# A change to a kernel

A Trainium2 kernel in Tile for eight cores. Each change is traced through the code before it is run; then its result is given, and at the end why.

## The inputs

From the reference program:

~~~python
D_MODEL = 2048
BATCH = 1
SEQ = 512
DEPTH = 1
D_MIX = D_MODEL
GDN_DK = 128
GDN_DV = 128
GDN_HEADS = (D_MIX // 2) // GDN_DV
GDN_CHUNK = 64
CONV_K = 5
HGRN_DK = 128
HGRN_DV = 128
HGRN_HEADS = (D_MIX - GDN_HEADS * GDN_DV) // HGRN_DV
HGRN_CHUNK = 32
D_FF = -(-8 * D_MODEL // (3 * 256)) * 256
NORM_EPS = 1e-6
GA_QK = GDN_HEADS * GDN_DK
GA_V = GDN_HEADS * GDN_DV
GDN_CONV_CH = 2 * GA_QK + GA_V
HB_K = HGRN_HEADS * HGRN_DK
HB_V = HGRN_HEADS * HGRN_DV
SPLIT_SIZES = (GDN_CONV_CH, GA_V, 2 * GDN_HEADS, 2 * GDN_HEADS, HB_K, 2 * HB_K, HB_V, HB_V)
D_IN = GDN_CONV_CH + GA_V + 4 * GDN_HEADS + 3 * HB_K + 2 * HB_V
kernel_name = "hybrid_gdn_hgrn2_parallel_bidir_block"
_drawn_inputs = setup_float32
def setup_float32(seed: int = 0) -> dict:
    key = jax.random.key(0)
    ks = jax.random.split(key, 16)
    f32 = jnp.float32
    nrm = lambda k, shape, fan_in: jax.random.normal(k, shape, f32) * fan_in ** -0.5
    gain = lambda k, shape: 1.0 + 0.02 * jax.random.normal(k, shape, f32)
    dt = jnp.exp(jax.random.uniform(ks[5], (DEPTH, 2, GDN_HEADS), f32,
                                    np.log(1e-3).astype(np.float32), np.log(0.1).astype(np.float32)))
    return {
        "x": jax.random.normal(ks[0], (BATCH, SEQ, D_MODEL), f32),
        "norm1_w": gain(ks[1], (DEPTH, D_MODEL)),
        "w_in": nrm(ks[2], (DEPTH, D_MODEL, D_IN), D_MODEL),
        "conv_w": nrm(ks[3], (DEPTH, CONV_K, GDN_CONV_CH), CONV_K),
        "gdn_a_log": jnp.log(jax.random.uniform(ks[4], (DEPTH, 2, GDN_HEADS), f32, 1.0, 16.0)),
        "gdn_dt_bias": dt + jnp.log(-jnp.expm1(-dt)),
        "gdn_norm_w": gain(ks[6], (DEPTH, GDN_DV)),
        "hgrn_lb_logits": 0.1 * jax.random.normal(ks[7], (DEPTH + 1, 2, HB_K), f32),
        "hgrn_norm_w": gain(ks[8], (DEPTH, HGRN_DV)),
        "w_out": nrm(ks[9], (DEPTH, D_MIX, D_MODEL), D_MIX),
        "norm2_w": gain(ks[10], (DEPTH, D_MODEL)),
        "w_gate": nrm(ks[11], (DEPTH, D_MODEL, D_FF), D_MODEL),
        "w_up": nrm(ks[12], (DEPTH, D_MODEL, D_FF), D_MODEL),
        "w_down": nrm(ks[13], (DEPTH, D_FF, D_MODEL), D_FF),
        "norm_f_w": gain(ks[14], (D_MODEL,)),
    }
def setup_float32(seed=0):
    import zlib
    import numpy as np
    out = dict(_drawn_inputs(seed))
    spreads = {}
    factors = {'norm1_w': 3.558,
     'gdn_norm_w': 6.728,
     'hgrn_lb_logits': 21.883,
     'hgrn_norm_w': 58.236,
     'norm2_w': 11.806,
     'norm_f_w': 7.734}
    for name, (base, spread) in spreads.items():
        noise = np.random.default_rng([zlib.crc32(name.encode()), seed]).standard_normal(out[name].shape)
        drawn = base * np.exp(spread * noise) if base else spread * noise
        out[name] = __import__('jax').numpy.asarray(drawn.astype(out[name].dtype))
    for name, factor in factors.items():
        out[name] = (out[name] * factor).astype(out[name].dtype)
    return out
def setup_inputs():
    return {k: jnp.asarray(v).astype(jnp.bfloat16) for k, v in setup_float32(0).items()}
~~~

## The kernel

This version passes the check below. Parts that the changes do not touch are left out, as marked.

~~~python
import concourse.bass as bass
from concourse import mybir
BF = mybir.dt.bfloat16
F32 = mybir.dt.float32
U8 = mybir.dt.uint8
ALU = mybir.AluOpType
AF = mybir.ActivationFunctionType
AX = mybir.AxisListType
SH = ("core_a", "core_b", "hbm")
RG = [list(range(8))]
EPS = 1e-6
NEG = -1.0e30
def input_shard_spec():
    return {
        "w_out": (None, None, SH),
        "w_gate": (None, None, SH),
        "w_up": (None, None, SH),
        "w_down": (None, SH, None),
        "norm2_w": (None, SH),
        "norm_f_w": (SH,),
    }
def allgather(tc, out, in_, stream=None):
    with tc.collective(replica_groups=RG, shared_outs=[out], sems=1, stream=stream) as cc:
        (recv,) = cc.sems
        inc = cc.remote_dma_broadcast_einops(out, in_, remote_sem=recv, repeat="R p f -> S p R f")
        cc.wait_inc(recv, inc, acquire=[out])
def alltoall(tc, out, in_, stream=None):
    with tc.collective(replica_groups=RG, shared_outs=[out], sems=1, stream=stream) as cc:
        (recv,) = cc.sems
        inc = cc.remote_dma_broadcast_einops(out, in_, remote_sem=recv, rearrange="R p S f -> S p R f")
        cc.wait_inc(recv, inc, acquire=[out])
def kernel(tc, ins, outs):
    nc = tc.nc
    V, S, G, T, Q = nc.vector, nc.scalar, nc.gpsimd, nc.tensor, nc.sync
    from contextlib import ExitStack
    with ExitStack() as es:
        cp = es.enter_context(tc.sbuf_pool(name="cp", bufs=1))
        wk = es.enter_context(tc.sbuf_pool(name="wk", bufs=2))
        pp = es.enter_context(tc.psum_pool(name="pp", bufs=1))
        def mm():
            return pp.tile([128, 512], F32, tag="mm", bufs=4, name="mm")
        def sc(dt=F32):
            return pp.tile([128, 512 if dt == F32 else 1024], dt, tag="sc", bufs=4, name="sc")
        spid = Q.partition_id()
        gpid = G.partition_id()
        vpid = V.partition_id()
        mhalf = cp.tile([128, 4], F32, name="mhalf")
        V.memset(mhalf[:], -0.5)
        def rsq(out, in_, scale, eps):
            V.tensor_scalar(out=out, in0=in_, scalar1=scale, scalar2=eps, op0=ALU.mult, op1=ALU.add)
            G.tensor_tensor(out=out, in0=out, in1=mhalf[:, 0:out.shape[1]], op=ALU.pow)
        x = ins["x"]
        win = ins["w_in"]
        xs = [cp.tile([128, 4, 512], BF, name=f"xs{q}", tag=f"xs{q}") for q in range(4)]
        wA = cp.tile([128, 16, 3, 128], BF, name="wA", tag="wA")
        wB = cp.tile([128, 16, 5, 128], BF, name="wB", tag="wB")
        wZ = cp.tile([128, 16, 128], BF, name="wZ", tag="wZ")
        wba = cp.tile([128, 16, 32], BF, name="wba")
        def wsrc(base, n, k0, k1):
            a = win[0, k0 * 128:k1 * 128, bass.ds(base + spid * 128, (n - 1) * 1024 + 128)]
            return a
        def load_cols(dst, base, g, k0, k1):
            Q.dma_start(out=dst, in_=win[0, k0 * 128:k1 * 128, bass.ds(spid * 128 + (base + g * 1024), 128)]
                        .rearrange("(k p) c -> p k c", p=128))
        for q in range(4):
            Q.dma_start(out=xs[q][:],
                        in_=x[0, :, q * 512:(q + 1) * 512].rearrange("(c p) d -> p c d", p=128))
            for g in range(3):
                load_cols(wA[:, q * 4:q * 4 + 4, g, :], 0, g, q * 4, q * 4 + 4)
        Q.dma_start(out=wba[:], in_=win[0, :, 4096:4128].rearrange("(k p) c -> p k c", p=128))
        for g in (1, 2, 0, 3):
            load_cols(wB[:, :, g, :], 4128, g, 0, 16)
        load_cols(wZ[:], 0, 3, 0, 16)
        load_cols(wB[:, :, 4, :], 4128, 4, 0, 16)
        wo = cp.tile([128, 16, 256], BF, name="wo")
        for h in range(2):
            Q.dma_start(out=wo[:, h * 8:h * 8 + 8, :],
                        in_=ins["w_out"][0, h * 1024:(h + 1) * 1024, :].rearrange("(k p) c -> p k c", p=128))
        xsh = cp.tile([128, 4, 256], BF, name="xsh")
        Q.dma_start(out=xsh[:], in_=x[0, :, bass.ds(spid * 256, 256)].rearrange("(c p) d -> p c d", p=128))
        wg = cp.tile([128, 16, 640], BF, name="wg", tag="wg")
        for h in range(4):
            Q.dma_start(out=wg[:, h * 4:h * 4 + 4, :], in_=ins["w_gate"][0, h * 512:h * 512 + 512, 0:640].rearrange("(k p) c -> p k c", p=128))
        wdt = []
        def load_wd():
            wdt.append(cp.tile([128, 3, 2048], BF, name="wd0", tag="wA"))
            wdt.append(cp.tile([128, 3, 2048], BF, name="wd1", tag="nCT"))
            for k in range(5):
                Q.dma_start(out=wdt[k // 3][:, k % 3, :], in_=ins["w_down"][0, k * 128:(k + 1) * 128, :])
            Q.dma_start(out=wdt[1][0:64, 2, :], in_=ins["w_down"][0, 640:704, :])
        prow = cp.tile([64, 128], BF, name="prow")
        G.memset(prow[:], 0.0)
        G.dma_start(out=prow[0:16, :], in_=ins["norm1_w"][0, :].rearrange("(k c) -> k c", c=128))
        for t in range(5):
            G.dma_start(out=prow[18 + 3 * t:21 + 3 * t, :],
                        in_=ins["conv_w"][0, t, :].rearrange("(g h c) -> h g c", g=3, c=128)[bass.ds(gpid, 1), :, :])
        for l in range(2):
            G.dma_start(out=prow[33 + 2 * l:35 + 2 * l, :],
                        in_=ins["hgrn_lb_logits"][l, :, :].rearrange("d (h c) -> h d c", c=128)[bass.ds(gpid, 1), :, :])
        G.dma_start(out=prow[16:18, :], in_=ins["norm2_w"][0, :].rearrange("(k c) -> k c", c=128))
        G.dma_start(out=prow[37:38, :], in_=ins["gdn_norm_w"][0:1, :])
        G.dma_start(out=prow[38:39, :], in_=ins["hgrn_norm_w"][0:1, :])
        adt = cp.tile([128, 2, 2], BF, name="adt")
        G.dma_start(out=adt[:, 0, :], in_=ins["gdn_a_log"][0, :, bass.ds(gpid, 1)].rearrange("d o -> o d").broadcast_to([128, 2]))
        G.dma_start(out=adt[:, 1, :], in_=ins["gdn_dt_bias"][0, :, bass.ds(gpid, 1)].rearrange("d o -> o d").broadcast_to([128, 2]))
        nfw = cp.tile([128, 256], BF, name="nfw")
        G.dma_start(out=nfw[:], in_=ins["norm_f_w"][:].rearrange("(o c) -> o c", o=1).broadcast_to([128, 256]))
        idf = cp.tile([128, 128], F32, name="idf")
        V.memset(idf[:], 1.0)
        G.affine_select(out=idf[:], in_=idf[:], pattern=[[1, 128]], compare_op=ALU.is_equal, fill=0.0, base=0, channel_multiplier=-1)
        idb = cp.tile([128, 128], BF, name="idb")
        V.tensor_copy(idb[:], idf[:])
        onesf = cp.tile([128, 128], F32, name="onesf")
        V.memset(onesf[:], 1.0)
        onesb = cp.tile([128, 128], BF, name="onesb")
        V.memset(onesb[:], 1.0)
        ones128 = cp.tile([128, 128], BF, name="ones128")
        V.memset(ones128[:], 128.0)
        tri = cp.tile([128, 2, 128], F32, name="tri")
        G.affine_select(out=tri[:, 0, :], in_=onesf[:], pattern=[[1, 128]], compare_op=ALU.is_ge, fill=0.0, base=0, channel_multiplier=-1)
        G.affine_select(out=tri[:, 1, :], in_=onesf[:], pattern=[[-1, 128]], compare_op=ALU.is_ge, fill=0.0, base=0, channel_multiplier=1)
        nmask = cp.tile([128, 2, 128], F32, name="nmask")
        V.tensor_scalar(out=nmask[:], in0=tri[:], scalar1=-NEG, scalar2=NEG, op0=ALU.mult, op1=ALU.add)
        lev = cp.tile([128, 7, 128], BF, name="lev")
        levu = cp.tile([128, 7, 128], U8, name="levu")
        blk = cp.tile([128, 7, 128], F32, name="blk", tag="xs1")
# ... lines 127 to 132 left out
        V.tensor_tensor(out=lev[:, 0, :], in0=blk[:, 0, :], in1=idf[:], op=ALU.subtract)
        V.tensor_tensor(out=lev[:, 1:7, :], in0=blk[:, 1:7, :], in1=blk[:, 0:6, :], op=ALU.subtract)
        V.tensor_copy(levu[:], lev[:])
        pT_ps = sc(BF)
        T.transpose(pT_ps[:, 0:64], prow[:], idb[0:64, 0:64])
        pT = cp.tile([128, 64], F32, name="pT")
        V.tensor_copy(pT[:], pT_ps[:, 0:64])
        n1 = pT[:, 0:16]
        n2 = pT[:, 16:18]
        gnw = pT[:, 37:38]
        hnw = pT[:, 38:39]
        dg = cp.tile([128, 15, 128], BF, name="dg", tag="W")
        for i in range(15):
            G.tensor_scalar(out=dg[:, i, :], in0=idb[:], scalar1=pT[:, 18 + i:19 + i], scalar2=None, op0=ALU.mult)
        lb = cp.tile([128, 2], F32, name="lb")
        V.tensor_tensor(out=lb[:], in0=pT[:, 33:35], in1=pT[:, 35:37], op=ALU.subtract)
        S.activation(out=lb[:], in_=lb[:], func=AF.Sigmoid)
        lb1 = cp.tile([128, 2], F32, name="lb1")
        V.tensor_scalar(out=lb1[:], in0=lb[:], scalar1=-1.0, scalar2=1.0, op0=ALU.mult, op1=ALU.add)
        dtb = cp.tile([128, 2], F32, name="dtb")
        V.tensor_copy(dtb[:], adt[:, 1, :])
        hT = cp.tile([128, 16, 512], BF, name="hT", tag="hT")
        ssp = cp.tile([128, 4, 4], F32, name="ssp")
        pq = [mm() for _ in range(3)]
        for q in range(4):
            for c in range(4):
                junk = wk.tile([128, 512], BF, name="junk", tag="b1", bufs=2)
                S.activation(out=junk[:], in_=xs[q][:, c, :], func=AF.Square, accum_out=ssp[:, c, q:q + 1])
            for kk in range(2):
                tp = sc(BF)
                for k2 in range(2):
                    k = q * 4 + kk * 2 + k2
                    for c in range(4):
                        T.transpose(tp[:, k2 * 512 + c * 128:k2 * 512 + (c + 1) * 128], xs[q][:, c, (kk * 2 + k2) * 128:(kk * 2 + k2 + 1) * 128], idb[:])
                    V.tensor_scalar(out=hT[:, k, :], in0=tp[:, k2 * 512:(k2 + 1) * 512], scalar1=n1[:, k:k + 1], scalar2=None, op0=ALU.mult)
            for g in (1, 0, 2):
                for k in range(q * 4, q * 4 + 4):
                    T.matmul(pq[g][:], wA[:, k, g, :], hT[:, k, :], start=(k == 0), stop=(k == 15))
        rst = cp.tile([128, 4], F32, name="rst")
        V.tensor_reduce(out=rst[:], in_=ssp[:], axis=AX.X, op=ALU.add)
        rsq(rst[:], rst[:], 1.0 / 2048, EPS)
        def rowbcast(cols, n):
            ps = sc()
            for c in range(n):
                T.matmul(ps[:, c * 128:(c + 1) * 128], cols[:, c:c + 1].broadcast_to([128, 128]), idf[:], start=True, stop=True)
            return ps
        rbp = rowbcast(rst, 4)
        rb = cp.tile([128, 512], F32, name="rb")
        V.tensor_copy(rb[:], rbp[:])
        bap = sc()
        for c in range(4):
            for k in range(16):
                T.matmul(bap[:, c * 32:c * 32 + 32], hT[:, k, c * 128:(c + 1) * 128], wba[:, k, :], start=(k == 0), stop=(k == 15))
        ba = cp.tile([128, 4, 32], F32, name="ba")
        V.tensor_tensor(out=ba[:], in0=bap[:, 0:128].rearrange("p (c n) -> p c n", n=32), in1=rst[:].unsqueeze(2).broadcast_to([128, 4, 32]), op=ALU.mult)
        bar = cp.tile([128, 4, 4], F32, name="bar")
        V.tensor_copy(bar[:], ba[:].rearrange("p c (t h) -> p t h c", h=8)[:, :, bass.ds(vpid, 1), :].rearrange("p t o c -> p t (o c)"))
        beta = cp.tile([128, 2, 4], F32, name="beta")
        S.activation(out=beta[:], in_=bar[:, 0:2, :], func=AF.Sigmoid)
        qkvp = cp.tile([128, 3, 516], BF, name="qkvp", tag="qkvp")
        V.memset(qkvp[:, :, 0:2], 0.0)
        V.memset(qkvp[:, :, 514:516], 0.0)
        qs = cp.tile([128, 3, 512], BF, name="qs")
        for g in (1, 0, 2):
            V.tensor_tensor(out=qkvp[:, g, 2:514], in0=pq[g][:], in1=rb[:], op=ALU.mult)
            cps = sc()
            for t in range(5):
                T.matmul(cps[:], dg[:, t * 3 + g, :], qkvp[:, g, t:t + 512], start=(t == 0), stop=(t == 4))
            sg = wk.tile([128, 512], F32, name="sg", tag="f2", bufs=2)
            S.activation(out=sg[:], in_=cps[:], func=AF.Sigmoid)
            V.tensor_tensor(out=qs[:, g, :], in0=cps[:], in1=sg[:], op=ALU.mult)
        ar = cp.tile([128, 2, 4], F32, name="ar")
        V.tensor_tensor(out=ar[:], in0=bar[:, 2:4, :], in1=dtb[:].unsqueeze(2).broadcast_to([128, 2, 4]), op=ALU.add)
        ab = cp.tile([128, 2, 4], F32, name="ab")
        V.scalar_tensor_tensor(out=ab[:], in0=ar[:], scalar=-1.0, in1=ar[:], op0=ALU.mult, op1=ALU.max)
        S.activation(out=ab[:], in_=ab[:], func=AF.Sigmoid)
        S.activation(out=ab[:], in_=ab[:], func=AF.Ln)
        nea = cp.tile([128, 2], F32, name="nea")
        S.activation(out=nea[:], in_=adt[:, 0, :], func=AF.Exp)
        V.tensor_scalar(out=nea[:], in0=nea[:], scalar1=-1.0, scalar2=None, op0=ALU.mult)
        gg = cp.tile([128, 2, 4], F32, name="gg")
        V.scalar_tensor_tensor(out=gg[:], in0=ar[:], scalar=0.0, in1=ab[:], op0=ALU.max, op1=ALU.subtract)
        V.tensor_tensor(out=gg[:], in0=gg[:], in1=nea[:].unsqueeze(2).broadcast_to([128, 2, 4]), op=ALU.mult)
        Gcp = sc()
        for d in range(2):
            T.matmul(Gcp[:, d * 4:d * 4 + 4], tri[:, d, :], gg[:, d, :], start=True, stop=True)
        Gc = cp.tile([128, 2, 4], F32, name="Gc")
        V.tensor_copy(Gc[:], Gcp[:, 0:8].rearrange("p (d c) -> p d c", d=2))
        DT = cp.tile([128, 2, 4, 128], F32, name="DT", tag="xs1")
        gbe = cp.tile([128, 2, 512], F32, name="gbe", tag="xs0")
        GT = cp.tile([128, 2, 4], F32, name="GT")
# ... lines 224 to 232 left out
        S.activation(out=DT[:], in_=DT[:], func=AF.Exp)
        gam = cp.tile([128, 2, 4], F32, name="gam")
        S.activation(out=gam[:], in_=Gc[:], func=AF.Exp)
        egt = cp.tile([128, 2, 4], F32, name="egt")
        V.tensor_tensor(out=egt[:], in0=GT[:], in1=Gc[:], op=ALU.subtract)
        S.activation(out=egt[:], in_=egt[:], func=AF.Exp)
        gl = cp.tile([128, 2, 4], F32, name="gl")
        S.activation(out=gl[:], in_=GT[:], func=AF.Exp)
        qkn = cp.tile([128, 2, 512], BF, name="qkn")
        for g in (1, 0):
            sq = wk.tile([128, 512], BF, name="sq", tag="b1", bufs=2)
            V.tensor_tensor(out=sq[:], in0=qs[:, g, :], in1=qs[:, g, :], op=ALU.mult)
            sp = sc()
            rq = wk.tile([128, 4], F32, name="rq", tag="rq")
# ... lines 247 to 255 left out
        kt = cp.tile([128, 4, 128], BF, name="kt")
        vt = cp.tile([128, 4, 128], BF, name="vt")
        S.copy(out=kt[:], in_=kvt_ps[:, 0:512].rearrange("p (c e) -> p c e", c=4))
        S.copy(out=vt[:], in_=kvt_ps[:, 512:1024].rearrange("p (c e) -> p c e", c=4))
        gk = cp.tile([128, 2, 4, 128], BF, name="gk", tag="gk")
        kd = cp.tile([128, 2, 4, 128], BF, name="kd", tag="kd")
# ... lines 262 to 268 left out
        Lt = cp.tile([128, 2, 4, 128], BF, name="Lt", tag="Lt")
# ... lines 270 to 272 left out
        nCT = cp.tile([128, 7, 2, 4, 128], BF, name="nCT", tag="nCT")
        nlev = cp.tile([128, 7, 128], BF, name="nlev")
        V.tensor_scalar(out=nlev[:], in0=lev[:], scalar1=-1.0, scalar2=None, op0=ALU.mult)
# ... lines 276 to 282 left out
        AqT = cp.tile([128, 2, 4, 128], BF, name="AqT")
        qd = cp.tile([128, 2, 4, 128], BF, name="qd", tag="qd")
# ... lines 285 to 287 left out
        X = cp.tile([128, 2, 4, 128], BF, name="X", tag="X")
        Y = cp.tile([128, 2, 4, 128], BF, name="Y")
# ... lines 290 to 295 left out
        for i in range(1, 7):
            m = 2 ** i
            nb = 128 // (2 * m)
            for d in range(2):
# ... lines 300 to 302 left out
                tt = wk.tile([128, 4, 128], BF, name="tt", tag="tt", bufs=3)
# ... lines 304 to 319 left out
        nWT = cp.tile([128, 2, 4, 128], BF, name="nWT")
        for d in range(2):
            wp = sc()
            for c in range(4):
                T.matmul(wp[:, c * 128:(c + 1) * 128], gk[:, d, c, :], Y[:, d, c, :], start=True, stop=True)
            S.activation(out=nWT[:, d], in_=wp[:].rearrange("p (c r) -> p c r", c=4), func=AF.Copy, scale=-1.0)
        Wv = cp.tile([128, 2, 4, 128], BF, name="Wv")
        Sb = cp.tile([128, 2, 4, 128], BF, name="Sb")
        Sf = cp.tile([128, 2, 4, 128], F32, name="Sf", tag="xs2")
        for step in range(4):
            for d in range(2):
                c = step if d == 0 else 3 - step
                cn = c + 1 if d == 0 else c - 1
                wps = sc()
                T.matmul(wps[:, 0:128], Y[:, d, c, :], vt[:, c, :], start=True, stop=(step == 0))
                if step > 0:
                    T.matmul(wps[:, 0:128], nWT[:, d, c, :], Sb[:, d, c, :], start=False, stop=True)
                S.activation(out=Wv[:, d, c, :], in_=wps[:, 0:128], func=AF.Copy, scale=beta[:, d, c:c + 1])
                if step < 3:
                    T.matmul(wps[:, 128:256], kd[:, d, c, :], Wv[:, d, c, :], start=True, stop=True)
                    if step == 0:
                        V.tensor_copy(Sf[:, d, cn, :], wps[:, 128:256])
                    else:
                        V.scalar_tensor_tensor(out=Sf[:, d, cn, :], in0=Sf[:, d, c, :], scalar=gl[:, d, c:c + 1], in1=wps[:, 128:256], op0=ALU.mult, op1=ALU.add)
                    V.tensor_copy(Sb[:, d, cn, :], Sf[:, d, cn, :])
        oA = sc()
        for c in range(4):
            ops = []
            for d in range(2):
                ops.append((Wv[:, d, c, :], AqT[:, d, c, :]))
                if not ((d == 0 and c == 0) or (d == 1 and c == 3)):
                    ops.append((Sb[:, d, c, :], qd[:, d, c, :]))
            for n, (l, r) in enumerate(ops):
                T.matmul(oA[:, c * 128:(c + 1) * 128], l, r, start=(n == 0), stop=(n == len(ops) - 1))
        def proj(w):
            ps = mm()
            for k in range(16):
                T.matmul(ps[:], w(k), hT[:, k, :], start=(k == 0), stop=(k == 15))
            return ps
        def evac(ps, name, dt=F32):
            t = cp.tile([128, 512], dt, name=name) if dt == BF else wk.tile([128, 512], dt, name=name, tag="f1", bufs=4)
            V.tensor_tensor(out=t[:], in0=ps[:], in1=rb[:], op=ALU.mult)
            return t
        ft = cp.tile([128, 2, 512], F32, name="ft", tag="xs3")
        for d in range(2):
            fr = evac(proj(lambda k, d=d: wB[:, k, 1 + d, :]), f"fr{d}")
            S.activation(out=fr[:], in_=fr[:], func=AF.Sigmoid)
            V.tensor_scalar(out=ft[:, d, :], in0=fr[:], scalar1=lb1[:, d:d + 1], scalar2=lb[:, d:d + 1], op0=ALU.mult, op1=ALU.add)
        qr = evac(proj(lambda k: wB[:, k, 0, :]), "qr")
        qsg = wk.tile([128, 512], F32, name="qsg", tag="f2", bufs=2)
        S.activation(out=qsg[:], in_=qr[:], func=AF.Sigmoid)
        qh = cp.tile([128, 512], BF, name="qh")
        G.tensor_tensor(out=qh[:], in0=qr[:], in1=qsg[:], op=ALU.mult)
        iT = evac(proj(lambda k: wB[:, k, 3, :]), "iT", BF)
        zr = evac(proj(lambda k: wZ[:, k, :]), "zr")
        gr = evac(proj(lambda k: wB[:, k, 4, :]), "gr")
        zsg = wk.tile([128, 512], F32, name="zsg", tag="f2", bufs=2)
        S.activation(out=zsg[:], in_=zr[:], func=AF.Sigmoid)
        zs = cp.tile([128, 512], F32, name="zs")
        V.scalar_tensor_tensor(out=zs[:], in0=zr[:], scalar=gnw, in1=zsg[:], op0=ALU.mult, op1=ALU.mult)
        gs = cp.tile([128, 512], F32, name="gs")
        S.activation(out=gs[:], in_=gr[:], func=AF.Sigmoid)
        G.tensor_scalar(out=gs[:], in0=gs[:], scalar1=hnw, scalar2=None, op0=ALU.mult)
        W = cp.tile([128, 4, 512], BF, name="W", tag="W")
        V.tensor_scalar(out=W[:, 0, :], in0=ft[:, 0, :], scalar1=-1.0, scalar2=1.0, op0=ALU.mult, op1=ALU.add)
        V.tensor_scalar(out=W[:, 3, :], in0=ft[:, 1, :], scalar1=-1.0, scalar2=1.0, op0=ALU.mult, op1=ALU.add)
        kfb = cp.tile([128, 512], BF, name="kfb")
        G.tensor_tensor(out=kfb[:], in0=W[:, 0, :], in1=W[:, 3, :], op=ALU.add)
        V.tensor_tensor(out=W[:, 2, :], in0=qh[:], in1=ft[:, 0, :], op=ALU.mult)
        V.tensor_tensor(out=W[:, 1, :], in0=qh[:], in1=ft[:, 1, :], op=ALU.mult)
        tot = [ft]
        for i in range(7):
            n = 512 >> (i + 1)
            t = cp.tile([128, 2, n], F32, name=f"tot{i}", tag="qkvp" if i == 0 else f"tot{i}")
# ... lines 394 to 396 left out
        AT = cp.tile([128, 4, 128], BF, name="AT")
# ... lines 398 to 401 left out
        V.tensor_tensor(out=AT[:], in0=lp[:].rearrange("p (c r) -> p c r", c=4), in1=idf[:].unsqueeze(1).broadcast_to([128, 4, 128]), op=ALU.mult)
        for i in range(7):
            m = 2 ** i
            nb = 64 // m
            Kl = wk.tile([128, 2, 512], BF, name="Kl", tag="Kl", bufs=2)
            def hv(ty, half):
                return W[:, ty, :].rearrange("p (b h e) -> p b h e", h=2, e=m)[:, :, half, :]
            def kv(s, half):
                return Kl[:, s, :].rearrange("p (b h e) -> p b h e", h=2, e=m)[:, :, half, :]
            V.tensor_copy(kv(0, 0), hv(0, 0))
# ... lines 412 to 428 left out
        vh = cp.tile([128, 4, 128], BF, name="vh")
        S.copy(out=vh[:], in_=tv_ps[:, 0:512].rearrange("p (c r) -> p c r", c=4))
# ... lines 431 to 435 left out
        kh = cp.tile([128, 2, 4, 128], BF, name="kh", tag="Lt")
        S.copy(out=kh[:, 0, 0:3], in_=kd_ps[:, 0:384].rearrange("p (c r) -> p c r", c=3))
        S.copy(out=kh[:, 1, 1:4], in_=kd_ps[:, 640:1024].rearrange("p (c r) -> p c r", c=3))
        Hb = cp.tile([128, 2, 4, 128], BF, name="Hb", tag="qd")
        Hf = cp.tile([128, 2, 4, 128], F32, name="Hf", tag="xs0")
# ... lines 441 to 455 left out
        for c in range(4):
            cs = slice(c * 128, (c + 1) * 128)
            ops = [(vh[:, c, :], AT[:, c, :])]
            if c > 0:
                ops.append((Hb[:, 0, c, :], W[:, 2, cs]))
            if c < 3:
                ops.append((Hb[:, 1, c, :], W[:, 1, cs]))
            for n, (l, r) in enumerate(ops):
                T.matmul(oB[:, cs], l, r, start=(n == 0), stop=(n == len(ops) - 1))
        wu = cp.tile([128, 16, 640], BF, name="wu", tag="wB")
        wgu = cp.tile([128, 16, 128], BF, name="wgu", tag="wZ")
        for h in range(4):
            Q.dma_start(out=wu[:, h * 4:h * 4 + 4, :], in_=ins["w_up"][0, h * 512:h * 512 + 512, 0:640].rearrange("(k p) c -> p k c", p=128))
        Q.dma_start(out=wgu[:, :, 0:64], in_=ins["w_gate"][0, :, 640:704].rearrange("(k p) c -> p k c", p=128))
        Q.dma_start(out=wgu[:, :, 64:128], in_=ins["w_up"][0, :, 640:704].rearrange("(k p) c -> p k c", p=128))
        yg = [cp.tile([128, 8, 512], BF, name="yg0", tag="wA"), cp.tile([128, 8, 512], BF, name="yg1", tag="nCT")]
        yy = cp.tile([128, 2, 512], BF, name="yy")
        def headnorm(o, gate, w):
            sq = wk.tile([128, 512], BF, name="sqo", tag="b1", bufs=2)
            S.activation(out=sq[:], in_=o[:], func=AF.Square)
            oz = wk.tile([128, 512], F32, name="oz", tag="f1", bufs=4)
            V.tensor_tensor(out=oz[:], in0=o[:], in1=gate[:], op=ALU.mult)
            sp = sc()
            rq = wk.tile([128, 4], F32, name="rq", tag="rq")
            for c in range(4):
                T.matmul(sp[:, c:c + 1], sq[:, c * 128:(c + 1) * 128], onesb[:, 0:1], start=True, stop=True)
            rsq(rq[:], sp[:, 0:4], 1.0 / 128, EPS)
            rn = rowbcast(rq, 4)
            V.tensor_tensor(out=yy[:, w, :], in0=oz[:], in1=rn[:], op=ALU.mult)
            allgather(tc, yg[w][:], yy[:, w, :])
        headnorm(oA, zs, 0)
        headnorm(oB, gs, 1)
        h2s = cp.tile([128, 2, 512], BF, name="h2s", tag="gk")
        x1b = cp.tile([128, 2, 512], BF, name="x1b", tag="kd")
        ssq = sc()
        sqs = cp.tile([128, 2, 512], BF, name="sqs", tag="X")
        for dt in range(2):
            ps = mm()
            ds_ = slice(dt * 128, (dt + 1) * 128)
            for k in range(16):
                T.matmul(ps[:], wo[:, k, ds_], yg[k // 8][:, k % 8, :], start=(k == 0), stop=False, skip_group_check=True)
            for c in range(4):
                T.matmul(ps[:, c * 128:(c + 1) * 128], xsh[:, c, ds_], idb[:], start=False, stop=(c == 3), skip_group_check=True)
            V.tensor_scalar(out=h2s[:, dt, :], in0=ps[:], scalar1=n2[:, dt:dt + 1], scalar2=None, op0=ALU.mult)
            S.activation(out=sqs[:, dt, :], in_=ps[:], func=AF.Square)
            S.copy(out=x1b[:, dt, :], in_=ps[:])
        hg = cp.tile([128, 8, 1024], BF, name="hg", tag="hT")
        allgather(tc, hg[:], h2s[:].rearrange("p a b -> p (a b)"))
        for c in range(4):
            for dt in range(2):
                T.matmul(ssq[:, c:c + 1], sqs[:, dt, c * 128:(c + 1) * 128], onesb[:, 0:1], start=(dt == 0), stop=(dt == 1))
        sst = cp.tile([128, 4], F32, name="sst")
        V.tensor_copy(sst[:], ssq[:, 0:4])
        ssg = cp.tile([128, 8, 4], F32, name="ssg")
        allgather(tc, ssg[:], sst[:])
        r2 = cp.tile([128, 4], F32, name="r2")
        V.tensor_reduce(out=r2[:], in_=ssg[:].rearrange("p r c -> p c r"), axis=AX.X, op=ALU.add)
        rsq(r2[:], r2[:], 1.0 / 2048, EPS)
        r2p = rowbcast(r2, 4)
        r2b = cp.tile([128, 512], F32, name="r2b")
        V.tensor_copy(r2b[:], r2p[:])
        load_wd()
        act = cp.tile([128, 6, 512], BF, name="act")
        def h2(k):
            return hg[:, k // 2, (k % 2) * 512:(k % 2) * 512 + 512]
        for f in range(6):
            gp = mm()
            if f < 5:
                up = mm()
                fs = slice(f * 128, (f + 1) * 128)
                for k in range(16):
                    T.matmul(gp[:], wg[:, k, fs], h2(k), start=(k == 0), stop=(k == 15))
                for k in range(16):
                    T.matmul(up[:], wu[:, k, fs], h2(k), start=(k == 0), stop=(k == 15))
                n, u = 128, up[:]
            else:
                for k in range(16):
                    T.matmul(gp[:], wgu[:, k, :], h2(k), start=(k == 0), stop=(k == 15))
                n, u = 64, gp[64:128, :]
            gsx = wk.tile([128, 512], F32, name="gsx", tag="f1", bufs=4)
            V.tensor_tensor(out=gsx[0:n], in0=gp[0:n, :], in1=r2b[0:n, :], op=ALU.mult)
            sl = wk.tile([128, 512], F32, name="sl", tag="f2", bufs=2)
            S.activation(out=sl[0:n], in_=gsx[0:n], func=AF.Silu)
            V.tensor_tensor(out=act[0:n, f, :], in0=sl[0:n], in1=u, op=ALU.mult)
        fb = cp.tile([128, 4, 8, 256], BF, name="fb", tag="hT")
        fgb = cp.tile([128, 2, 8, 260], BF, name="fgb", tag="wB")
        otb = cp.tile([128, 2, 8, 256], BF, name="otb", tag="wg")
        for c in range(4):
            cs = slice(c * 128, (c + 1) * 128)
            part = fb[:, c % 2]
            for n in range(4):
                dp = mm() if n % 2 else sc()
                ns = slice(n * 512, (n + 1) * 512)
                for k in range(6):
                    kp = 128 if k < 5 else 64
                    T.matmul(dp[:], act[0:kp, k, cs], wdt[k // 3][0:kp, k % 3, ns], start=(k == 0), stop=(k == 5))
                pv = part[:, 2 * n:2 * n + 2, :].rearrange("p a b -> p (a b)")
                if n % 2:
                    S.activation(out=pv, in_=dp[:], func=AF.Copy, scale=r2[:, c:c + 1])
                else:
                    V.tensor_scalar(out=pv, in0=dp[:], scalar1=r2[:, c:c + 1], scalar2=None, op0=ALU.mult)
            rc = fb[:, 2 + c % 2]
            alltoall(tc, rc, part)
            xp = sc()
            for r in range(8):
                T.matmul(xp[:, 0:256], idb[:], rc[:, r, :], start=(r == 0), stop=False, skip_group_check=True)
            for dt in range(2):
                T.matmul(xp[:, dt * 128:(dt + 1) * 128], x1b[:, dt, cs], idb[:], start=False, stop=(dt == 1), skip_group_check=True)
            pay = wk.tile([128, 260], BF, name="pay", tag="pay")
            V.tensor_tensor(out=pay[:, 0:256], in0=xp[:, 0:256], in1=nfw[:], op=ALU.mult)
            sj = wk.tile([128, 256], BF, name="sj", tag="b1", bufs=2)
            sp3 = pay[:, 256:260].bitcast(F32)
            V.memset(sp3[:, 1:2], 0.0)
            S.activation(out=sj[:], in_=xp[:, 0:256], func=AF.Square, accum_out=sp3[:, 0:1])
            fg = fgb[:, c % 2]
            allgather(tc, fg.bitcast(F32), pay[:].bitcast(F32))
            r3 = wk.tile([128, 1], F32, name="r3", tag="r3")
            V.tensor_reduce(out=r3[:], in_=fg[:, :, 256:260].bitcast(F32)[:, :, 0], axis=AX.X, op=ALU.add)
            rsq(r3[:], r3[:], 1.0 / 2048, EPS)
            ot = otb[:, c % 2]
            V.tensor_scalar(out=ot, in0=fg[:, :, 0:256], scalar1=r3[:, 0:1], scalar2=None, op0=ALU.mult)
            Q.dma_start(out=outs[0][0, cs, :].rearrange("p (a b) -> p a b", a=8), in_=ot)
~~~

## The check

Each version is built for the chip and then run in the instruction-level simulator with its race detector on. The run must end, and the outputs must be finite and agree with the reference within bounds. A version can fail by a data race, a semaphore race, a deadlock, NaN or inf, wrong values, a read of memory that it has not written, or a refusal by the build. The simulator fills memory that was never written with NaN and refuses most reads of bytes that still belong to an earlier tile. Tile gives a tile its slot at its first write; tiles of one tag take their slots in the order in which the code first writes them, while other ready work may be reordered; a deadlock over slots is found when the kernel is built.

## Change 1, to the kernel above

~~~diff
--- before.py
+++ after.py
@@ -15,7 +15,7 @@
         "w_out": (None, None, SH),
         "w_gate": (None, None, SH),
         "w_up": (None, None, SH),
-        "w_down": (None, SH, None),
+        "w_down": (None, None, SH),
         "norm2_w": (None, SH),
         "norm_f_w": (SH,),
     }
@@ -38,14 +38,16 @@
         wk = es.enter_context(tc.sbuf_pool(name="wk", bufs=2))
         pp = es.enter_context(tc.psum_pool(name="pp", bufs=1))
         def mm():
-            return pp.tile([128, 512], F32, tag="mm", bufs=4, name="mm")
+            return pp.tile([128, 512], F32, tag="mm", bufs=3, name="mm")
         def sc(dt=F32):
-            return pp.tile([128, 512 if dt == F32 else 1024], dt, tag="sc", bufs=4, name="sc")
+            return pp.tile([128, 512 if dt == F32 else 1024], dt, tag="sc", bufs=3, name="sc")
         spid = Q.partition_id()
         gpid = G.partition_id()
         vpid = V.partition_id()
         mhalf = cp.tile([128, 4], F32, name="mhalf")
         V.memset(mhalf[:], -0.5)
+        epst = cp.tile([128, 1], F32, name="epst")
+        V.memset(epst[:], EPS)
         def rsq(out, in_, scale, eps):
             V.tensor_scalar(out=out, in0=in_, scalar1=scale, scalar2=eps, op0=ALU.mult, op1=ALU.add)
             G.tensor_tensor(out=out, in0=out, in1=mhalf[:, 0:out.shape[1]], op=ALU.pow)
@@ -81,13 +83,7 @@
         wg = cp.tile([128, 16, 640], BF, name="wg", tag="wg")
         for h in range(4):
             Q.dma_start(out=wg[:, h * 4:h * 4 + 4, :], in_=ins["w_gate"][0, h * 512:h * 512 + 512, 0:640].rearrange("(k p) c -> p k c", p=128))
-        wdt = []
-        def load_wd():
-            wdt.append(cp.tile([128, 3, 2048], BF, name="wd0", tag="wA"))
-            wdt.append(cp.tile([128, 3, 2048], BF, name="wd1", tag="nCT"))
-            for k in range(5):
-                Q.dma_start(out=wdt[k // 3][:, k % 3, :], in_=ins["w_down"][0, k * 128:(k + 1) * 128, :])
-            Q.dma_start(out=wdt[1][0:64, 2, :], in_=ins["w_down"][0, 640:704, :])
+        wdr = ins["w_down"][0].rearrange("(r f) c -> f r c", r=8)
         prow = cp.tile([64, 128], BF, name="prow")
         G.memset(prow[:], 0.0)
         G.dma_start(out=prow[0:16, :], in_=ins["norm1_w"][0, :].rearrange("(k c) -> k c", c=128))
@@ -151,7 +147,9 @@
         V.tensor_scalar(out=lb1[:], in0=lb[:], scalar1=-1.0, scalar2=1.0, op0=ALU.mult, op1=ALU.add)
         dtb = cp.tile([128, 2], F32, name="dtb")
         V.tensor_copy(dtb[:], adt[:, 1, :])
-        hT = cp.tile([128, 16, 512], BF, name="hT", tag="hT")
+        hTs = [cp.tile([128, 8, 512], BF, name=f"hT{i}", tag=f"hT{i}") for i in range(2)]
+        def hT(k):
+            return hTs[k // 8][:, k % 8, :]
         ssp = cp.tile([128, 4, 4], F32, name="ssp")
         pq = [mm() for _ in range(3)]
         for q in range(4):
@@ -164,10 +162,10 @@
                     k = q * 4 + kk * 2 + k2
                     for c in range(4):
                         T.transpose(tp[:, k2 * 512 + c * 128:k2 * 512 + (c + 1) * 128], xs[q][:, c, (kk * 2 + k2) * 128:(kk * 2 + k2 + 1) * 128], idb[:])
-                    V.tensor_scalar(out=hT[:, k, :], in0=tp[:, k2 * 512:(k2 + 1) * 512], scalar1=n1[:, k:k + 1], scalar2=None, op0=ALU.mult)
+                    V.tensor_scalar(out=hT(k), in0=tp[:, k2 * 512:(k2 + 1) * 512], scalar1=n1[:, k:k + 1], scalar2=None, op0=ALU.mult)
             for g in (1, 0, 2):
                 for k in range(q * 4, q * 4 + 4):
-                    T.matmul(pq[g][:], wA[:, k, g, :], hT[:, k, :], start=(k == 0), stop=(k == 15))
+                    T.matmul(pq[g][:], wA[:, k, g, :], hT(k), start=(k == 0), stop=(k == 15))
         rst = cp.tile([128, 4], F32, name="rst")
         V.tensor_reduce(out=rst[:], in_=ssp[:], axis=AX.X, op=ALU.add)
         rsq(rst[:], rst[:], 1.0 / 2048, EPS)
@@ -182,7 +180,7 @@
         bap = sc()
         for c in range(4):
             for k in range(16):
-                T.matmul(bap[:, c * 32:c * 32 + 32], hT[:, k, c * 128:(c + 1) * 128], wba[:, k, :], start=(k == 0), stop=(k == 15))
+                T.matmul(bap[:, c * 32:c * 32 + 32], hT(k)[:, c * 128:(c + 1) * 128], wba[:, k, :], start=(k == 0), stop=(k == 15))
         ba = cp.tile([128, 4, 32], F32, name="ba")
         V.tensor_tensor(out=ba[:], in0=bap[:, 0:128].rearrange("p (c n) -> p c n", n=32), in1=rst[:].unsqueeze(2).broadcast_to([128, 4, 32]), op=ALU.mult)
         bar = cp.tile([128, 4, 4], F32, name="bar")
@@ -354,7 +352,7 @@
         def proj(w):
             ps = mm()
             for k in range(16):
-                T.matmul(ps[:], w(k), hT[:, k, :], start=(k == 0), stop=(k == 15))
+                T.matmul(ps[:], w(k), hT(k), start=(k == 0), stop=(k == 15))
             return ps
         def evac(ps, name, dt=F32):
             t = cp.tile([128, 512], dt, name=name) if dt == BF else wk.tile([128, 512], dt, name=name, tag="f1", bufs=4)
@@ -489,18 +487,21 @@
         x1b = cp.tile([128, 2, 512], BF, name="x1b", tag="kd")
         ssq = sc()
         sqs = cp.tile([128, 2, 512], BF, name="sqs", tag="X")
-        for dt in range(2):
-            ps = mm()
-            ds_ = slice(dt * 128, (dt + 1) * 128)
-            for k in range(16):
-                T.matmul(ps[:], wo[:, k, ds_], yg[k // 8][:, k % 8, :], start=(k == 0), stop=False, skip_group_check=True)
-            for c in range(4):
-                T.matmul(ps[:, c * 128:(c + 1) * 128], xsh[:, c, ds_], idb[:], start=False, stop=(c == 3), skip_group_check=True)
-            V.tensor_scalar(out=h2s[:, dt, :], in0=ps[:], scalar1=n2[:, dt:dt + 1], scalar2=None, op0=ALU.mult)
-            S.activation(out=sqs[:, dt, :], in_=ps[:], func=AF.Square)
-            S.copy(out=x1b[:, dt, :], in_=ps[:])
-        hg = cp.tile([128, 8, 1024], BF, name="hg", tag="hT")
-        allgather(tc, hg[:], h2s[:].rearrange("p a b -> p (a b)"))
+        hg = [cp.tile([128, 8, 512], BF, name=f"hg{dt}", tag=f"hT{dt}") for dt in range(2)]
+        wps = [mm() for _ in range(2)]
+        for w in range(2):
+            for dt in range(2):
+                ds_ = slice(dt * 128, (dt + 1) * 128)
+                if w == 0:
+                    for c in range(4):
+                        T.matmul(wps[dt][:, c * 128:(c + 1) * 128], xsh[:, c, ds_], idb[:], start=(c == 0), stop=False, skip_group_check=True)
+                for k in range(8):
+                    T.matmul(wps[dt][:], wo[:, w * 8 + k, ds_], yg[w][:, k, :], start=False, stop=(w == 1 and k == 7), skip_group_check=True)
+                if w == 1:
+                    V.tensor_scalar(out=h2s[:, dt, :], in0=wps[dt][:], scalar1=n2[:, dt:dt + 1], scalar2=None, op0=ALU.mult)
+                    allgather(tc, hg[dt][:], h2s[:, dt, :])
+                    S.activation(out=sqs[:, dt, :], in_=wps[dt][:], func=AF.Square)
+                    S.copy(out=x1b[:, dt, :], in_=wps[dt][:])
         for c in range(4):
             for dt in range(2):
                 T.matmul(ssq[:, c:c + 1], sqs[:, dt, c * 128:(c + 1) * 128], onesb[:, 0:1], start=(dt == 0), stop=(dt == 1))
@@ -508,70 +509,88 @@
         V.tensor_copy(sst[:], ssq[:, 0:4])
         ssg = cp.tile([128, 8, 4], F32, name="ssg")
         allgather(tc, ssg[:], sst[:])
+        def rsa(out, in_, scale):
+            S.activation(out=out, in_=in_, func=AF.Ln, scale=scale, bias=epst[:, 0:1])
+            S.activation(out=out, in_=out, func=AF.Exp, scale=-0.5)
         r2 = cp.tile([128, 4], F32, name="r2")
         V.tensor_reduce(out=r2[:], in_=ssg[:].rearrange("p r c -> p c r"), axis=AX.X, op=ALU.add)
-        rsq(r2[:], r2[:], 1.0 / 2048, EPS)
+        rsa(r2[:], r2[:], 1.0 / 2048)
         r2p = rowbcast(r2, 4)
         r2b = cp.tile([128, 512], F32, name="r2b")
         V.tensor_copy(r2b[:], r2p[:])
-        load_wd()
-        act = cp.tile([128, 6, 512], BF, name="act")
-        def h2(k):
-            return hg[:, k // 2, (k % 2) * 512:(k % 2) * 512 + 512]
+        wd = [cp.tile([128, 8, 3, 256], BF, name="wd0", tag="wA"), cp.tile([128, 8, 3, 256], BF, name="wd1", tag="nCT")]
         for f in range(6):
+            n = 128 if f < 5 else 64
+            V.tensor_copy(wd[f // 3][0:1, 0:1, f % 3, 0:1], hg[1][0:1, 0:1, 0:1])
+            Q.dma_start(out=wd[f // 3][0:n, :, f % 3, :], in_=wdr[f * 128:f * 128 + n, :, :])
+        x1t = cp.tile([128, 4, 256], F32, name="x1t", tag="xs1")
+        for h in range(2):
+            xp = sc(BF)
+            for c2 in range(2):
+                c = h * 2 + c2
+                for dt in range(2):
+                    T.transpose(xp[:, c2 * 256 + dt * 128:c2 * 256 + (dt + 1) * 128], x1b[:, dt, c * 128:(c + 1) * 128], idb[:])
+            V.tensor_copy(x1t[:, 2 * h:2 * h + 2, :], xp[:, 0:512].rearrange("p (a b) -> p a b", a=2))
+        act = cp.tile([128, 2, 512], BF, name="act")
+        ag = [cp.tile([128, 8, 512], BF, name="ag0", tag="wo"), cp.tile([128, 8, 512], BF, name="ag1")]
+        acc = [pp.tile([128, 2, 256], F32, tag="acc", bufs=2, name=f"acc{h}") for h in range(2)]
+        def gate_up(f):
             gp = mm()
             if f < 5:
                 up = mm()
                 fs = slice(f * 128, (f + 1) * 128)
-                for k in range(16):
-                    T.matmul(gp[:], wg[:, k, fs], h2(k), start=(k == 0), stop=(k == 15))
-                for k in range(16):
-                    T.matmul(up[:], wu[:, k, fs], h2(k), start=(k == 0), stop=(k == 15))
+                for dt in range(2):
+                    for ps, w_ in ((gp, wg), (up, wu)):
+                        for r in range(8):
+                            T.matmul(ps[:], w_[:, 2 * r + dt, fs], hg[dt][:, r, :], start=(dt == 0 and r == 0), stop=(dt == 1 and r == 7), skip_group_check=True)
                 n, u = 128, up[:]
             else:
-                for k in range(16):
-                    T.matmul(gp[:], wgu[:, k, :], h2(k), start=(k == 0), stop=(k == 15))
+                for dt in range(2):
+                    for r in range(8):
+                        T.matmul(gp[:], wgu[:, 2 * r + dt, :], hg[dt][:, r, :], start=(dt == 0 and r == 0), stop=(dt == 1 and r == 7))
                 n, u = 64, gp[64:128, :]
             gsx = wk.tile([128, 512], F32, name="gsx", tag="f1", bufs=4)
             V.tensor_tensor(out=gsx[0:n], in0=gp[0:n, :], in1=r2b[0:n, :], op=ALU.mult)
             sl = wk.tile([128, 512], F32, name="sl", tag="f2", bufs=2)
             S.activation(out=sl[0:n], in_=gsx[0:n], func=AF.Silu)
-            V.tensor_tensor(out=act[0:n, f, :], in0=sl[0:n], in1=u, op=ALU.mult)
-        fb = cp.tile([128, 4, 8, 256], BF, name="fb", tag="hT")
-        fgb = cp.tile([128, 2, 8, 260], BF, name="fgb", tag="wB")
-        otb = cp.tile([128, 2, 8, 256], BF, name="otb", tag="wg")
-        for c in range(4):
-            cs = slice(c * 128, (c + 1) * 128)
-            part = fb[:, c % 2]
-            for n in range(4):
-                dp = mm() if n % 2 else sc()
-                ns = slice(n * 512, (n + 1) * 512)
-                for k in range(6):
-                    kp = 128 if k < 5 else 64
-                    T.matmul(dp[:], act[0:kp, k, cs], wdt[k // 3][0:kp, k % 3, ns], start=(k == 0), stop=(k == 5))
-                pv = part[:, 2 * n:2 * n + 2, :].rearrange("p a b -> p (a b)")
-                if n % 2:
-                    S.activation(out=pv, in_=dp[:], func=AF.Copy, scale=r2[:, c:c + 1])
-                else:
-                    V.tensor_scalar(out=pv, in0=dp[:], scalar1=r2[:, c:c + 1], scalar2=None, op0=ALU.mult)
-            rc = fb[:, 2 + c % 2]
-            alltoall(tc, rc, part)
-            xp = sc()
+            V.tensor_tensor(out=act[0:n, f % 2, :], in0=sl[0:n], in1=u, op=ALU.mult)
+            allgather(tc, ag[f % 2][0:n], act[0:n, f % 2, :])
+        def down(f, c):
+            n = 128 if f < 5 else 64
             for r in range(8):
-                T.matmul(xp[:, 0:256], idb[:], rc[:, r, :], start=(r == 0), stop=False, skip_group_check=True)
-            for dt in range(2):
-                T.matmul(xp[:, dt * 128:(dt + 1) * 128], x1b[:, dt, cs], idb[:], start=False, stop=(dt == 1), skip_group_check=True)
+                T.matmul(acc[c // 2][:, c % 2, :], ag[f % 2][0:n, r, c * 128:(c + 1) * 128], wd[f // 3][0:n, r, f % 3, :],
+                         start=(f == 0 and r == 0), stop=(f == 5 and r == 7), skip_group_check=True)
+        for f in range(6):
+            gate_up(f)
+            if f == 5:
+                S.preload_act_table_set("natural_log_exp_and_others")
+            if f > 0:
+                for c in range(4):
+                    down(f - 1, c)
+        fgb = cp.tile([128, 4, 8, 260], BF, name="fgb", tag="wB")
+        otb = cp.tile([128, 4, 8, 256], BF, name="otb", tag="wg")
+        def last(c):
+            down(5, c)
+            x2 = wk.tile([128, 256], F32, name="x2", tag="x2")
+            V.scalar_tensor_tensor(out=x2[:], in0=acc[c // 2][:, c % 2, :], scalar=r2[:, c:c + 1], in1=x1t[:, c, :], op0=ALU.mult, op1=ALU.add)
             pay = wk.tile([128, 260], BF, name="pay", tag="pay")
-            V.tensor_tensor(out=pay[:, 0:256], in0=xp[:, 0:256], in1=nfw[:], op=ALU.mult)
-            sj = wk.tile([128, 256], BF, name="sj", tag="b1", bufs=2)
             sp3 = pay[:, 256:260].bitcast(F32)
             V.memset(sp3[:, 1:2], 0.0)
-            S.activation(out=sj[:], in_=xp[:, 0:256], func=AF.Square, accum_out=sp3[:, 0:1])
-            fg = fgb[:, c % 2]
-            allgather(tc, fg.bitcast(F32), pay[:].bitcast(F32))
+            sj = wk.tile([128, 256], BF, name="sj", tag="b1", bufs=2)
+            S.activation(out=sj[:], in_=x2[:], func=AF.Square, accum_out=sp3[:, 0:1])
+            V.tensor_tensor(out=pay[:, 0:256], in0=x2[:], in1=nfw[:], op=ALU.mult)
+            allgather(tc, fgb[:, c].bitcast(F32), pay[:].bitcast(F32))
+        def fin(c):
+            cs = slice(c * 128, (c + 1) * 128)
+            fg = fgb[:, c]
             r3 = wk.tile([128, 1], F32, name="r3", tag="r3")
             V.tensor_reduce(out=r3[:], in_=fg[:, :, 256:260].bitcast(F32)[:, :, 0], axis=AX.X, op=ALU.add)
-            rsq(r3[:], r3[:], 1.0 / 2048, EPS)
-            ot = otb[:, c % 2]
+            rsa(r3[:], r3[:], 1.0 / 2048)
+            ot = otb[:, c]
             V.tensor_scalar(out=ot, in0=fg[:, :, 0:256], scalar1=r3[:, 0:1], scalar2=None, op0=ALU.mult)
             Q.dma_start(out=outs[0][0, cs, :].rearrange("p (a b) -> p a b", a=8), in_=ot)
+        for c in range(4):
+            last(c)
+            if c > 0:
+                fin(c - 1)
+        fin(3)
~~~

### Trace

1. The diff, in order.
 - Spec: `w_down` is sharded by column, 5632 x 256 per core.
 - PSUM: `mm` and `sc` go from 4 to 3 slots. A later tag `acc` has 2.
 - `epst` [128,1] is new and is memset to EPS.
 - `load_wd` goes and the view `wdr` comes.
 - `hT` splits into `hT0` and `hT1`, 8192 B each, read through `hT(k)`.
 - The output projection is reordered over `wps[2]`. `hg` splits in two, with one allgather per half.
 - `rsa` (Ln, then Exp) replaces `rsq` for `r2` and `r3`.
 - `wd0` and `wd1` are [128,8,3,256]. Each has a one-element touch before its DMA.
 - `x1t` holds transposed `x1b`.
 - `act` has 2 slots. `ag0` takes tag `wo`; `ag1` is new.
 - `down` accumulates over f into `acc`. The alltoall goes.
 - `fgb` and `otb` get 4 slots. `last` and `fin` are pipelined.

2. PSUM count. An `mm` or `sc` tile is 2 KiB, one bank. `acc` is 2*256*4 = 2048 B, one bank. The sum 3+3+2 = 8 equals the eight banks.

3. Does `mm` with 3 slots block? `pq` takes all three, and each is freed by its `qkvp` evacuation. No printed line asks for a fourth before that. `wps` uses two. `gate_up` takes `gp` and `up`; the next trip's `gp` takes the third slot and its `up` waits for the previous evacuation, which needs nothing from the new trip. No cycle.

4. Does `sc` with 3 slots block? While `oA` is held, the HGRN lines use the other two slots; several of those lines are left out. In `headnorm(oA, ...)`, `oB` is also live. `sp` takes the third slot. `rn` can take the one `oA` frees once `sq` and `oz` have read it. The printed lines close.

5. Projection groups. For w=0, `start=(c == 0)` on columns 0:128 clears the written-bits of the whole 2 KiB bank; the Trainium skill's PSUM page says so. Columns 128:512 then arrive with `start=False` on clear bits, so they overwrite. The `wo` matmuls add on set bits. Each `wps[dt]` has its own bank. These groups are right.

6. `hg` and weight indices. Old k = 2*rank+dt; the new code uses `w_[:, 2 * r + dt, fs]` with `hg[dt][:, r, :]`, the same pairing. `gp` and `up` interleave but lie in separate banks, each with one start at dt=0, r=0. Correct.

7. `wdr` splits rows as r*704+f. Trip f=0 loads rows 0..127 of each rank's block; f=5 loads 640..703 with n=64. `ag[f % 2][0:n, r, ...]` holds rank r's act block f, so the contraction matches. The touch copy is [1,1,1] to [1,1,1], and the DMA overwrites it. For f=5 only partitions 0:64 of `wd1` slot 2 are read, and those are written.

8. Slot reuse across trips: `act` and `ag` alternate on f%2. `gate_up(2)` rewrites `ag0` after `down(0, ...)`, which was issued in trip 1. Local ordering comes from tile tracking. Remote ordering rests on `shared_outs`; the Trainium skill does not say how that is arbitrated.

9. Does `down` accumulate correctly? The line is `start=(f == 0 and r == 0)`, target `acc[c // 2][:, c % 2, :]`.
 - f=0, c=0, r=0: start clears bank `acc[0]`'s bits and writes columns 0:256. r=1..7 add. Columns 0:256 hold the f=0 sum with bits set.
 - f=0, c=1, r=0: start again, on columns 256:512 of the same bank. The zero region is the whole bank over the four written quadrants, so the bits of columns 0:256 are cleared while their data stays. r=1..7 set bits only on 256:512.
 - f=1, c=0, r=0: `start=False` finds columns 0:256 clear, so it overwrites. The f=0 sum for c=0 is gone. r=1..7 add.
 - f=1, c=1: bits are set, so it adds.
 - f=2..5: no further start; all add.

 The same happens in `acc[1]`: c=2 loses f=0 and c=3 is whole. `skip_group_check=True` silences a group check and restores no bit. Matmuls write in issue order, and both halves belong to one tile, so no schedule avoids the loss.

10. Size of the loss: f=0 covers 8*128 = 1024 of 5632 feed-forward rows, about 18 percent of the terms, for tokens 0:128 and 256:384. `norm2_w` is scaled by 11.806, so the feed-forward term is not small beside `x1t`. The rows stay finite and differ by far more than bf16 rounding.

11. Could anything stop earlier? Space first. `ag1` adds 8192, `act` saves 4096, `x2` adds 2048, `epst` a few bytes.
 - Loads and weights, xs through `wg`: 84992.
 - Constants through `pT`: 7552.
 - `W` 4096, hT 16384, `rb` 2048, `ba` 512, `qkvp` 3096, `qs` 3072, `qkn` 2048, `kt`/`vt` 2048, `gk`/`kd`/`Lt` 6144, `nCT` 14336, `nlev` 1792: running 148120.
 - Seven 2048 B tiles 14336, `iT`/`qh`/`kfb` 3072, `zs`/`gs` 4096, `tot` 2016, `AT`/`vh` 2048, `yy` 2048, `r2b` 2048, `act` 2048, `ag1` 8192: 188024.
 - Small tiles about 650, `wk` about 24630: near 213300.

 The skill's SBUF page gives about 208 KiB usable, 212992 B, an approximate figure. The sum sits a few hundred bytes past it, without padding or left-out tiles. That is a real risk of refusal, but too fine to be certain from an approximate limit.

12. Remaining operands. `fgb` 16640 B and `otb` 16384 B fit their 20480 B tags. `epst` is written before `rsa`. `x2` reads one PSUM tensor. `rsa` gives (scale*x+eps)^-0.5, as before. `pay[:, 256:260]` holds the fp32 sum and its zeroed neighbour, both written. `preload_act_table_set` comes after the last Silu in code; its handling is not shown.

13. Weighing. The cleared written-bits in `acc` are certain on every schedule and raise no error, so finite wrong rows for c=0 and c=2 are the expected first failure. The SBUF total is the main alternative. The forecast is wrong values.

Verdict before the run: it gives wrong values (chance of passing: 4 in 100).

### Result

The version was refused by the build.

~~~text
ValueError: Not enough space for pool "wk" with 24.1875 kb per partition, max_allocated=0 in MemoryType.SB. There was 23.375 kb per partition left
Pool allocated at kernel.py:47
~~~

## Trying a fix

Step 11 found the space risk: `wk` asks for 24.1875 kb, 23.375 kb are left, so 832 bytes are missing. Untagged `act` costs 2048 bytes; the dead 4096-byte slot `xs2` can hold it. Step 9's cleared bits in `acc` also need one `start` per bank.

~~~diff
--- before.py
+++ after.py
@@ -532,5 +532,5 @@
                     T.transpose(xp[:, c2 * 256 + dt * 128:c2 * 256 + (dt + 1) * 128], x1b[:, dt, c * 128:(c + 1) * 128], idb[:])
             V.tensor_copy(x1t[:, 2 * h:2 * h + 2, :], xp[:, 0:512].rearrange("p (a b) -> p a b", a=2))
-        act = cp.tile([128, 2, 512], BF, name="act")
+        act = cp.tile([128, 2, 512], BF, name="act", tag="xs2")
         ag = [cp.tile([128, 8, 512], BF, name="ag0", tag="wo"), cp.tile([128, 8, 512], BF, name="ag1")]
         acc = [pp.tile([128, 2, 256], F32, tag="acc", bufs=2, name=f"acc{h}") for h in range(2)]
@@ -560,5 +560,5 @@
             for r in range(8):
                 T.matmul(acc[c // 2][:, c % 2, :], ag[f % 2][0:n, r, c * 128:(c + 1) * 128], wd[f // 3][0:n, r, f % 3, :],
-                         start=(f == 0 and r == 0), stop=(f == 5 and r == 7), skip_group_check=True)
+                         start=(f == 0 and r == 0 and c % 2 == 0), stop=(f == 5 and r == 7), skip_group_check=True)
         for f in range(6):
             gate_up(f)
~~~

Moving `act` frees 2048 bytes, leaving about 25.375 kb for `wk`. `Sf` is done long before `act` is written. In each `acc` bank the even c clears the bits once, and the odd c overwrites on clear bits and then adds. Both halves belong to one tile, so their order should hold. The risks left are three-slot `sc` in left-out lines and the remote rewrites of `ag`. Chance of passing: 77 in 100.

The patched version passed the check.

The run confirms that the space now suffices and that the patched lines pass together; the patched version was not run on a chip. The patch cures the refusal and gives up no printed overlap, since `Sf` ends in the scan, long before the gate and up trips. Giving `x2` an existing `wk` tag would also save 2048 bytes. The `start` hunk had no run alone, so the loss that it prevents is not proven by a run.

## Why change 1 failed

Every distinct tag reserves its largest tile times its `bufs`, rounded up to 32 B, and the pools share the budget of about 208 KiB that the Trainium skill's SBUF page gives. Before the change 5344 B were spare. The growth is 4128 B in `cp` (`ag1` 8192, `epst` 32, `act` less 4096) and 2048 B for the two slots of `x2`, 6176 B in all.

The second fault follows the PSUM rule of step 9: while two groups are open in one bank on the same quadrants, only the first group issued there may have `start`. No run showed it.

On a chip. The build refuses this version, so no program exists and nothing reaches a chip.

The trace in hindsight. Step 11 reached the right place and stopped short. It put `wk` at "about 24630" and the total at "near 213300", over about 208 KiB, yet called that "too fine to be certain", and step 13 ranked it second. What was not checked is the rounding of each slot to 32 B.

The small `cp` tiles that are printed come to 864 B when rounded, where "about 650" is their sum without padding, `qkvp` gains 8, and `wk` is 24768. That gives 188024 + 872 + 24768 = 213664, which is about 800 over on printed tiles alone. Left-out tiles could only add to it. A build refusal also precedes any wrong value, so ranking the `acc` fault first inverted the order.

Step 9's `start=(f == 0 and r == 0)` fault was not run, since the build refused the version that has it. By the PSUM rule it would drop the f=0 sums of c=0 and c=2. The patched version does not have it: its `and c % 2 == 0` lets the second half overwrite on clear bits.

To carry over. When a change adds or enlarges a tag while the pools nearly fill the budget, add all the SBUF pools that are open at the same time in bytes with every slot rounded up to 32 B, and count each tag's largest tile times its `bufs`. For pools open at the same time and without `offset=`, a sum that exceeds the budget from the printed tiles alone is a refusal, met before any wrong value.
